# A change to a kernel

A Trainium2 kernel in raw Bass. Each change is traced through the code before it is run; then its result is given, and at the end why.

## The inputs

From the reference program:

~~~python
D_MODEL = 1024
BATCH = 1
SEQ = 256
DEPTH = 1
LRU_WIDTH = 1024
LRU_HEADS = 16
LRU_HEAD_DIM = LRU_WIDTH // LRU_HEADS
LRU_CONV = 4
LRU_C = 8.0
HYENA_WIDTH = 1024
HYENA_ORDER = 2
HYENA_CONV = 3
FILTER_EMB = 33
FILTER_BANDS = (FILTER_EMB - 1) // 2
FILTER_HIDDEN = 64
DECAY_FAST = 0.3
DECAY_SLOW = 1.5
DECAY_TARGET = 1e-2
N_BRANCHES = 2
IN_COLS = 2 * LRU_WIDTH + (HYENA_ORDER + 1) * HYENA_WIDTH + N_BRANCHES * D_MODEL
N_EXPERTS = 16
CAPACITY_FACTOR = 2
D_FF_EXPERT = 2 * D_MODEL
EPS = 1e-6
DEPTH_2 = 2
CHUNK = 64
N_MEM = 256
HEAD_DIM = 64
A_HEADS = 6
A_WIDTH = A_HEADS * HEAD_DIM
A_DECAY_LORA = 32
A_ICLR_LORA = 32
A_VRES_LORA = 32
A_GATE_LORA = 64
A_GN_EPS = 64e-5
A_PROJ = 3 * A_WIDTH + A_DECAY_LORA + A_ICLR_LORA + A_GATE_LORA
B_HEADS = 6
B_WIDTH = B_HEADS * HEAD_DIM
B_PREV_CHUNKS = 8
B_BAND = (B_PREV_CHUNKS + 1) * CHUNK
REL_MAX = 256
N_REL = CHUNK - 1 + REL_MAX + 1
C_GROUPS = 4
C_GROUP_DIM = 64
C_WIDTH = C_GROUPS * C_GROUP_DIM
X_HEADS = 4
def setup_inputs(seed=0):
    out = dict(first_inputs(seed))
    for name, value in second_inputs(seed + 1).items():
        if name != "x":
            out[name + "_2"] = value
    return out
def setup_inputs(seed=0):
    import zlib
    import numpy as np
    out = dict(_drawn_inputs(seed))
    spreads = {}
    factors = {'g_mix': 3.905,
     'lru_b_r': 8.0,
     'lru_b_i': 8.0,
     'conv_b_b': 8.0,
     'filt_b1': 5.806,
     'filt_b2': 2.816,
     'filt_freq': 8.0,
     'g_ffn': 3.399,
     'g_final': 4.459,
     'a_k_k_2': 8.0,
     'a_gn_b_2': 6.207,
     'b_q_gain_2': 5.756,
     'b_k_gain_2': 5.164,
     'norm_cross_2': 4.269,
     'norm_mem_2': 2.908,
     'x_q_gain_2': 4.378,
     'x_k_gain_2': 4.433}
    for name, (base, spread) in spreads.items():
        noise = np.random.default_rng([zlib.crc32(name.encode()), seed]).standard_normal(out[name].shape)
        drawn = base * np.exp(spread * noise) if base else spread * noise
        out[name] = __import__('jax').numpy.asarray(drawn.astype(out[name].dtype))
    for name, factor in factors.items():
        out[name] = (out[name] * factor).astype(out[name].dtype)
    return out
~~~

## The kernel

This version passes the check below. Parts that the changes do not touch are left out, as marked.

~~~python
import math
from contextlib import ExitStack
import numpy as np
import concourse.bass as bass
from concourse import mybir
F32 = mybir.dt.float32
F32R = mybir.dt.float32r
ALU = mybir.AluOpType
ACT = mybir.ActivationFunctionType
AXX = mybir.AxisListType.X
P = 128
T = 256
TT = T // P
D = 1024
KD = D // P
# ... lines 16 to 20 left out
EXPERTS, CAP, FE = 16, 32, 2048
# ... lines 22 to 35 left out
    cols, at = {}, 0
# ... lines 37 to 51 left out
    cols, at = {}, 0
# ... lines 53 to 58 left out
def constants():
# ... lines 60 to 96 left out
    tt = np.linspace(0.0, 1.0, T, dtype=f4)[:, None]
# ... lines 98 to 100 left out
    lo, hi = math.log(1e-2) / 1.5, math.log(1e-2) / 0.3
# ... lines 102 to 105 left out
    for part, first, count in (("a_x", 0, 4), ("hy_v", 8, 4), ("hy_x1", 12, 4), ("hy_x2", 16, 4),
                               ("a_gate", 4, 4), ("gates", 20, 8)):
# ... lines 108 to 111 left out
    after = []
# ... lines 113 to 127 left out
class Banks:
    def __init__(self, plan, banks, sems):
        self.banks, self.sems, self.reader, self.count, self.at = banks, sems, [], [], {}
        seen = {"act": 0, "dve": 0, None: 0}
        for g, (key, reader) in enumerate(plan):
# ... lines 133 to 137 left out
    def bank(self, key):
        return self.banks[self.at[key] % 4]
    def was_read(self, eng, key):
        g = self.at[key]
        eng.wait_ge(self.sems[self.reader[g]], self.count[g])
    def claim(self, pe, key):
        g = self.at[key]
        assert g == self.next, (key, g, self.next)
        self.next += 1
        if g >= 4 and self.reader[g - 4]:
            pe.wait_ge(self.sems[self.reader[g - 4]], self.count[g - 4])
        return self.banks[g % 4]
def dense_plan():
    plan = []
    for part, count, reader in (("a_x", 4, "dve"), ("hy_v", 4, "dve"), ("hy_x1", 4, "dve"), ("hy_x2", 4, "dve"),
                                ("a_gate", 4, "act"), ("gates", 8, "act"),
                                ("w_a_out", 4, "dve"), ("w_b_out", 4, "dve"), ("w_o", 4, "dve")):
# ... lines 155 to 167 left out
def small_plan():
    plan = []
    def add(reader, *key):
        plan.append((key, reader))
    add("act", "norm", "g_mix")
# ... lines 173 to 181 left out
    for n in range(2):
        for half in range(2):
            for tt in range(TT):
                for d in range(2):
                    add("dve", "taps", n, half, tt, d)
        for half in range(2):
            for m in range(4):
                add("act", "spec_k", n, half, m)
        for half in range(2):
            for f in range(2):
                for im in range(2):
# ... lines 193 to 204 stand in the diff
    for l in range(LAYERS):
        add("act", "norm", f"norm_ffn1{l}")
        for i in range(4):
            add("dve", "ffn1", l, i)
        add("act", "norm", f"norm_mix{l}")
        for i in range(3):
            add("act", "qk_norm", l, i)
# ... lines 212 to 234 left out
        for tt in range(TT):
# ... lines 236 to 268 left out
def program(nc, A, out):
    ctx = ExitStack()
    with ctx:
        def sb(name, shape, dt=F32):
            return ctx.enter_context(nc.sbuf_tensor(name, shape, dt))
# ... lines 274 to 278 left out
        def S(name):
            if name not in sems:
                sems[name] = ctx.enter_context(nc.semaphore(name))
            return sems[name]
# ... lines 283 to 288 left out
        sq = sb("sq", [P, KD, T])
        rstd = sb("rstd", [P, T])
        tiny = sb("tiny", [P, 64])
# ... lines 292 to 299 left out
        ctx.enter_context(nc.sbuf_tensor("scr_rest", [P, SCR - 2 * KD * T], F32))
        psd = [ctx.enter_context(nc.psum_tensor(f"psd{i}", [P, 512], F32)) for i in range(4)]
        psx = [ctx.enter_context(nc.psum_tensor(f"psx{i}", [P, 512], F32)) for i in range(4)]
        def at(kib, *shape, parts=P):
            n = math.prod(shape)
            v = scr[0:parts, int(kib * 256):int(kib * 256) + n]
            assert kib * 256 + n <= SCR
            names = " ".join("abcd"[:len(shape)])
            return v if len(shape) == 1 else v.rearrange(
                f"p ({names}) -> p {names}", **{k: s for k, s in zip("abcd", shape)})
        def pc(name, i=0, lo=0, hi=P):
            return par[lo:hi, PCOL[name] + i:PCOL[name] + i + 1]
        def cst(name, n):
            return con[:, CCOL[name]:CCOL[name] + n]
        ident, ones, bones = cst("ident", P), cst("ones", P), cst("bones", P)
        eps_col = con[:, CCOL["eps"]:CCOL["eps"] + 1]
        gneps_col = con[:, CCOL["gneps"]:CCOL["gneps"] + 1]
        plan, MOE, after = stream_plan()
        AFTER = MOE + EXPERTS * ESLOTS
        SN = {(k, i): n for n, (k, i, _, _) in enumerate(plan)}
# ... lines 320 to 335 left out
        XB = Banks(small_plan(), psx, x_read)
        def slot_of(key):
            return SN[key if key in SN else (key, key[3])]
        def d_ready(eng, key):
            eng.wait_ge(slots_done, slot_of(key) + 1)
            return DB.bank(key)
        def x_ready(eng, *key):
            eng.wait_ge(x_done, XB.at[key] + 1)
            return XB.bank(key)
# ... lines 345 to 357 left out
        def cut_ahead(cutter, key):
            n = slot_of(key)
            last = max(s for s in dense_slots if (s < MOE) == (n < MOE))
            for l in range(LAYERS):
                if n <= SN[(("mix_in", l), 10)]:
                    last = min(last, SN[(("mix_in", l), 10)])
            cutter.upto(min(dense_slots[min(dense_at[n] + 2, len(dense_slots) - 1)], last))
        def prime(cutter, key):
            cutter.upto(dense_slots[dense_at[slot_of(key)] + 1])
        def m2(bank):
            return bank[:, :].rearrange("p (m t) -> p m t", m=2)
        def tri(bank, n=P):
            return bank[:, 0:HP * n].rearrange("p (q n) -> p q n", q=HP)
        NORMS = ["g_mix", "g_ffn", "g_final"]
        for l in range(LAYERS):
            NORMS += [f"norm_ffn1{l}", f"norm_mix{l}", f"norm_cross{l}", f"norm_ffn2{l}"]
        sq_ready, h_ready = S("sq_ready"), S("h_ready")
        def x_made(eng, part, l, i):
            if part == "g_final":
                eng.wait_ge(h_ready, 4 * NORMS.index(part) + i + 1)
            elif part in ("moe_acc", "ffn1", "ffn2"):
                XB.was_read(eng, (part, i) if l is None else (part, l, i))
            else:
                DB.was_read(eng, (part if l is None else (part, l), i))
# ... lines 382 to 387 left out
        v_tok, x1_tok, x2 = at(32, TT, D), at(40, TT, D), at(48, 8, T)
        bd, lr, li, le, lh = at(56, 4, 8, P), at(72, 8, T), at(80, 8, T), at(88, 8, T), sq
        w3h, decay, taps_s, taps_d = at(56, 2, 2, 512, parts=64), at(64, TT, D), hx_at(0, TT, D), hx_at(8, TT, D)
        spec_k, spec_y = at(72, 4, D), hx_at(0, 4, D)
        fwd, inv = at(0, TT, 2 * T), at(4, 4, T)
        filt_w, zT = rstd, at(72, T, parts=33)
        gated = at(88, 8, T)
        h_tok, onehot = at(0, TT, D), at(8, TT, EXPERTS, CAP)
        weighted, PT, xs = at(12, TT, 4, CAP), at(13, T), at(14, KD, CAP)
        aff, lg, slots = at(15, TT, 16), at(15.25, TT, 16), at(15.5, TT, 16)
# ... lines 398 to 403 stand in the diff
        kv_st, k_sq, k_rs, k_gain = at(26, 512), at(28, 2, T), at(30, T), at(15.75, LAYERS, 2)
        kv = nc.dram_tensor("kv", (LAYERS, 8, P, 512), F32, kind="Internal").ap()
        sg, fa = at(0, 2, 2, T), at(4, 2, 2, T)
        fa_hi, fa_lo = (halves[:, i * 1024:(i + 1) * 1024].rearrange("p (f i t) -> p f i t", f=2, i=2) for i in (2, 3))
        ycat, pb, ts = at(0, 8, T), at(8, NPB, T), at(29, 10, T)
        al, rt, be, kt = at(39, HP, T), at(42, HP, T), at(45, HP, T), at(48, HP, T)
        rs3 = al
        rq = tiny[:, 52:64]
        v_tm, ab, bm, km = hx_at(8, TT, AW), at(85.5, 6, P), at(51, HP, P), at(57, HP, P)
        MATS = {n: [at(63 + 1.5 * (2 * i + p), HP, P) for p in range(2)] for i, n in enumerate(
# ... lines 414 to 419 left out
        yc2, spread = sq[:, 0:2, :].rearrange("p a t -> p (a t)")[:, 0:AW], at(90, 6, 64)
        sqf = sq[:, :, :].rearrange("p a t -> p (a t)")
# ... lines 422 to 429 left out
        mn_hi, mn_lo = (halves[:, i * 2048:(i + 1) * 2048].rearrange("p (k t) -> p k t", k=KD) for i in (0, 1))
        xk, xv, xq = at(64, 8, T), at(80, TT, D), at(32, 8, T)
# ... lines 432 to 435 left out
        squares_of = {g: late_sq for g in NORMS if g.startswith(("norm_ffn", "norm_mix", "norm_cross"))}
        SUMMED = [g for g in NORMS if g in squares_of]
# ... lines 438 to 441 left out
        def _(pe):
            act_halves = (h_hi, h_lo)
            def done(ins):
                ins.then_inc(x_done, 1)
            def cut(n, **kw):
                j = dense_at[n]
                pe.wait_ge(lo_cut, 2 * j + 1)
                name = list(kw)[0]
                return [w[j % 2][:, :].rearrange(f"p ({name} c) -> p {name} c", **kw) for w in (w_hi, w_lo)]
            def rest_cut(n):
                pe.wait_ge(lo_cut, 2 * dense_at[n] + 2)
            def three(o, w, a, start, stop, **kw):
# ... lines 454 to 481 stand in the diff
                by_piece = g is not None or ready is not None
                tiles = [(m, k) for k in range(KD) for m in range(2)] if by_piece else [
                    (m, k) for m in range(2) for k in range(KD)]
                for m, k in tiles:
                    if g is not None and m == 0 and k % 2 == 0:
                        pe.wait_ge(h_ready, 4 * NORMS.index(g) + k // 2 + 1)
                    if ready and m == 0 and k % 2 == 0:
                        pe.wait_ge(S(ready[0]), ready[1] + k // 2 + 1)
                    if m == 0 and k == KD // 2:
                        rest_cut(slot_of(key))
                    c = slice(m * P, (m + 1) * P)
                    first = (m, k) == (0, 0) if by_piece else k == 0
                    mm = three(b[:, m, :], [v[:, k, c] for v in w], [v[:, k, :] for v in rhs],
                               first, k == KD - 1, skip_group_check=by_piece)
                mm.then_inc(slots_done, 1)
            def ffn(which, l):
                for f in range(FSTEPS + 1):
                    if f < FSTEPS:
                        dense((which, l, "gate", f), g=f"norm_{which}{l}" if f == 0 else None)
                        if f == 0:
                            norm(f"norm_{which}{l}")
                        dense((which, l, "up", f))
                    e = f - 1
                    if f:
# ... lines 506 to 510 left out
                        def down(i, dt):
                            c = slice(dt * P, (dt + 1) * P)
                            return three(acc[dt // 2][:, dt % 2, :], [v[:, i, c] for v in w],
                                         [v[:, e % 2, i, :] for v in (fa_hi, fa_lo)],
                                         e == 0 and i == 0 and dt % 2 == 0, e == FSTEPS - 1 and i == 1,
                                         skip_group_check=True)
# ... lines 517 to 583 left out
            for n in range(2):
                pe.wait_ge(S(f"w3_in{n}"), 16)
                for half in range(2):
                    for tt in range(TT):
                        for d in range(2):
                            b = XB.claim(pe, ("taps", n, half, tt, d))
                            done(pe.matmul(b[:, :], sq[0:64, 2, tt * P:(tt + 1) * P], w3h[:, d, half, :],
# ... lines 591 to 619 left out
                            mm = pe.matmul(b[:, :], inv[:, m, tt * P:(tt + 1) * P],
                                           spec_y[:, m, half * 512:(half + 1) * 512], start=(m == 0), stop=(m == 3))
                    else:
                        for c in range(2):
                            for m in range(4):
                                mm = pe.matmul(m2(b)[:, c, :], spec_y[:, m, (2 * i + c) * P:(2 * i + c + 1) * P],
                                               inv[:, m, :], start=(m == 0), stop=(m == 3))
                    done(mm)
# ... lines 628 to 660 stand in the diff
                               skip_group_check=True)
            mm.then_inc(S("x_moved"), 1)
            pe.wait_ge(S("slotT"), 1)
            for tt in range(TT):
                mm = pe.transpose(psd[3][:, tt * 16:tt * 16 + 16], slotT[:, tt * P:(tt + 1) * P], ident[0:16, 0:16])
            mm.then_inc(S("slots_turned"), 1)
            XB.was_read(pe, ("h_tok", 1, 1))
            turn = psd[0][:, :].rearrange("p (b n) -> p b n", b=4)
# ... lines 669 to 672 left out
            def expert(pair, e, keys):
                first = e * ESLOTS
                pe.wait_ge(S("onehot"), 1)
                for k in range(KD):
                    for tt in range(TT):
                        mm = pe.matmul(psd[0][:, k * CAP:(k + 1) * CAP], h_tok[:, tt, k * P:(k + 1) * P],
# ... lines 679 to 682 left out
                for t in range(16):
                    s = first + t
                    landed(pair, s)
                    for j in range(4):
                        mm = pe.matmul(psd[t // 8][32 * j:32 * j + 32, :], xs[:, t % 8, :],
                                       e_ring[s % ERING][:, j * 512:(j + 1) * 512], start=(t % 8 == 0), stop=(t % 8 == 7),
                                       skip_group_check=True)
# ... lines 690 to 694 left out
                for tt in range(TT):
                    mm = pe.transpose(psd[1][:, tt * P:(tt + 1) * P],
# ... lines 697 to 708 left out
                for t in range(0, 8, 2):
                    for q in (t, t + 1):
                        landed(pair, first + 16 + q)
                    for half in range(2):
                        for j in range(4):
                            n, kt_ = first + 16 + t + j // 2, 2 * t + j
                            mm = pe.matmul(psd[2 + half][32 * j:32 * j + 32, :],
                                           actT[:, kt_ % 4, 32 * (kt_ // 4):32 * (kt_ // 4) + 32],
                                           down_rows(n)[:, j % 2, half * 512:(half + 1) * 512], start=(t == 0), stop=(t == 6),
                                           skip_group_check=True)
# ... lines 719 to 739 left out
            for l in range(LAYERS):
# ... lines 741 to 758 left out
                key = (("mix_in", l), 10)
# ... lines 760 to 829 left out
                def turned(tt, names):
                    for x_ in names:
# ... lines 832 to 834 left out
                        elif tt == 0:
                            pe.wait_ge(S("rw_scaled"), 4 * l + "abk".index(x_) + 1)
# ... lines 837 to 848 left out
                def from_state(b, g):
                    DB.was_read(pe, (("state", l), g - 1))
                    c = g % 4
                    for q in range(HP):
                        for p in range(2):
                            mm = pe.matmul(tri(b)[rows[p], q, c * CH:(c + 1) * CH], Xs[rows[p], g - 1, q, :],
                                           RT[rows[p], q, c * CH:(c + 1) * CH], start=False, stop=(c == 3),
                                           skip_group_check=True)
# ... lines 857 to 876 left out
                def mix_out_part(i, ks, flag, first=False, last=False):
                    key = (("mix_out", l), i)
# ... lines 879 to 1077 left out
        def _(act):
            def read(ins):
                ins.then_inc(x_read["act"], 1)
            def copy(o, i):
                return act.activation(o, i, ACT.Copy)
            def cut_weights(j, n, half):
# ... lines 1084 to 1087 left out
                act.activation(w_hi[j % 2][:, c], ring[n % RING][:, c], ACT.Copy).then_inc(hi_cut, 1)
            cutter = Cutter(act, cut_weights)
            pieces = [0]
            def cut_act(src, hi, ready=None):
# ... lines 1092 to 1096 left out
                copy(hi, src).then_inc(S("act_hi_cut"), 1)
            ffn_pieces = [0]
            def cut_acts(src, hi, pieces_=range(4), mid=None):
                for i in pieces_:
                    two = slice(2 * i, 2 * i + 2)
# ... lines 1102 to 1104 left out
            def norm(g, part=None, l=None, src=None, hi=h_hi, each=None, between=None, before_cut=None, mid=None):
                q = NORMS.index(g)
                src = x if src is None else src
                if q and part != "g_final":
                    act.wait_ge(h_ready, 4 * q)
                for i in range(4):
                    if each:
                        each(i)
                    if part:
                        x_made(act, part, l, i)
                    act.activation(sq[:, 2 * i:2 * i + 2, :], src[:, 2 * i:2 * i + 2, :],
                                   ACT.Square).then_inc(sq_ready, 1)
                if between:
                    between()
                b = x_ready(act, "norm", g)
                read(act.activation(rstd[:, :], b[:, 0:T], ACT.Sqrt, bias=eps_col, scale=1.0 / D))
                if before_cut:
                    before_cut()
                if hi is not None:
                    cut_acts(h, hi, mid=mid)
            def scaled_hi(g, i, hi):
                pieces[0] += 1
                ffn_pieces[0] += 1
                for k in (2 * i, 2 * i + 1):
                    ins = act.activation(hi[:, k, :], x[:, k, :], ACT.Copy, scale=pc(g, k))
                ins.then_inc(S("act_hi_cut"), 1)
            def late_norm(g, part, l, first, each=None, hi=h_hi):
                for i in range(4):
# ... lines 1133 to 1135 left out
                    two = slice(2 * i, 2 * i + 2)
                    scaled_hi(g, i, hi)
                    act.activation(late_sq[:, two, :], x[:, two, :], ACT.Square).then_inc(sq_ready, 1)
# ... lines 1139 to 1156 left out
            act.activation(tiny[:, 16:32], tiny[:, 0:16], ACT.Exp, scale=-1.0).then_inc(S("lam_exp"), 1)
# ... lines 1158 to 1166 left out
            def lru(d, first, second):
                if d:
                    act.wait_ge(S("lru_scan"), 1)
                for kind, (dst, bias) in enumerate(((lr, "lru_b_r"), (li, "lru_b_i"))):
                    for i in range(4):
                        b = m2(x_ready(act, "lru", d, kind, i))
                        for m in range(2):
                            c = 2 * i + m
                            ins = act.activation(dst[:, c, :], b[:, m, :], ACT.Sigmoid, bias=pc(bias, 8 * d + c))
                        read(ins)
                act.drain()
                for c in range(KD):
                    act.activation(le[:, c, :], lr[:, c, :], ACT.Exp, scale=tiny[:, 48 + 8 * d + c:49 + 8 * d + c])
                cut_ahead(cutter, first)
                act.drain()
                for c in range(KD):
                    act.activation(lr[:, c, :], lr[:, c, :], ACT.Exp, scale=tiny[:, 32 + 8 * d + c:33 + 8 * d + c])
                act.drain().then_inc(S("lru_exp"), 1)
                cut_ahead(cutter, second)
                act.wait_ge(S("lru_neg"), d + 1)
                act.activation(le[:, :, :], le[:, :, :], ACT.Sqrt, bias=1.0).then_inc(S("lru_mult"), 1)
            def gates(i):
                if i < 7:
                    cut_ahead(cutter, ("gates", i))
# ... lines 1191 to 1193 left out
            for i in range(4):
                cut_ahead(cutter, ("a_gate", i))
# ... lines 1196 to 1203 left out
            cut_ahead(cutter, ("gates", 7))
            for i in range(2):
                cut_ahead(cutter, ("w_a_out", 2 * i))
                act.wait_ge(S("filt_red"), i + 1)
                act.activation(sq[0:64, 1 + i, :], sq[0:64, 1 + i, :], ACT.Sin).then_inc(S("filt_sin"), 1)
            cut_ahead(cutter, ("w_a_out", 3))
            for tt in (0, 1):
                act.activation(decay[:, tt, :], decay[:, 1, :], ACT.Exp,
                               scale=con[:, CCOL["negt"] + tt:CCOL["negt"] + tt + 1])
                act.drain()
            act.drain().then_inc(S("decay"), 1)
            for n in range(2):
                for half in range(2):
                    for m in range(4):
                        b = x_ready(act, "spec_k", n, half, m)
                        read(copy(spec_k[:, m, half * 512:(half + 1) * 512], b[:, :]))
            cut_acts(x2, h_hi)
# ... lines 1221 to 1237 stand in the diff
                    act.wait_ge(slots_done, PAIR * pair + first + 8)
                    act.activation(sg_e, psd[0][:, :], ACT.Silu).then_inc(S("sg_e"), 1)
                    act.wait_ge(S("turned"), 2 * pair + e + 1)
                    copy(actT[:, :, :], psd[0][:, :].rearrange("p (b n) -> p b n", b=4)).then_inc(S("actT"), 1)
                    act.wait_ge(S("kv_made"), 2 * pair + e + 1)
                    if keys:
                        act.activation(k_sq, m2(psd[0]), ACT.Square).then_inc(S("k_squared"), 1)
                    act.wait_ge(S("kv_stage_free"), 32 * pair + 16 * e + 16)
                    copy(kv_st, psd[0][:, :]).then_inc(S("kv_read"), 1)
                    act.wait_ge(slots_done, PAIR * pair + first + ESLOTS)
                    copy(ye[:, 0, :], psd[2][:, :]).then_inc(S("ye_ready"), 1)
                    if keys:
                        act.wait_ge(S("k_summed"), 2 * pair + e + 1)
                        act.activation(k_rs, psd[1][:, 0:T], ACT.Sqrt, bias=eps_col,
                                       scale=1.0 / 256).then_inc(S("k_root"), 1)
# ... lines 1253 to 1261 left out
            norm("g_final", "moe_acc", hi=None)
            for l in range(LAYERS):
# ... lines 1264 to 1272 left out
                for i in range(11):
                    cut_ahead(cutter, (("mix_in", l), i))
                    if 5 <= i < 8:
                        DB.was_read(act, (("mix_in", l), i))
                        act.activation(sq[:, 2 * i - 10:2 * i - 8, :], pb[:, 2 * i:2 * i + 2, :],
                                       ACT.Square).then_inc(S("qk_sq"), 1)
                    if i == 8:
                        b = x_ready(act, "qk_norm", l, 0)
                        read(act.activation(rq, b[:, 0:12], ACT.Sqrt, bias=eps_col, scale=1.0 / 64))
                        for n in range(2):
                            b = m2(x_ready(act, "qk_norm", l, 1 + n))
                            read(act.activation(rs3[:, 2 * n:2 + n, :], b[:, 0:2 - n, :], ACT.Sqrt, bias=eps_col,
                                                scale=1.0 / 64))
# ... lines 1286 to 1288 left out
                for hd in range(6):
                    act.wait_ge(S("score_max"), 6 * l + hd + 1)
                    for it, (lo_, hi_) in enumerate(((0, P), (P, AW))):
                        act.activation(prob[:, hd, lo_:hi_], prob[:, hd, lo_:hi_], ACT.Exp,
                                       bias=tiny[:, 2 * hd + it:2 * hd + it + 1],
                                       accum_out=tiny[:, 12 + 2 * hd + it:13 + 2 * hd + it])
# ... lines 1295 to 1302 left out
                for m in range(2):
                    ins = act.activation(ycat[:, 6 + m, :], b[:, m, :], ACT.Copy, scale=pc(f"c_pool_scale{l}", m))
                read(ins)
                act.wait_ge(S("kk_raw"), l + 1)
                act.activation(sq[:, 0:3, :], kk, ACT.Square).then_inc(S("kk_sq"), 1)
# ... lines 1308 to 1312 left out
                for kind, (dst, bias) in enumerate(((rt, "a_w0"), (aa, "a_a0"), (gg, None))):
                    for i in range(2):
                        b = m2(x_ready(act, "lora", l, kind, i))
                        for m in range(2 if i == 0 else 1):
                            j = 2 * i + m
                            ins = copy(dst[:, j, :], b[:, m, :]) if bias is None else act.activation(
                                dst[:, j, :], b[:, m, :], ACT.Sigmoid, bias=pc(f"{bias}{l}", j))
                        read(ins)
                if l:
                    b = x_ready(act, "vdown", l)
                    read(copy(vtmp, b[0:32, 0:T]))
                    for i in range(2):
                        b = m2(x_ready(act, "vup", l, i))
                        for m in range(2 if i == 0 else 1):
                            j = 2 * i + m
                            ins = act.activation(yy[:, j, :], b[:, m, :], ACT.Sigmoid, bias=pc("a_v0", j))
# ... lines 1329 to 1331 left out
                act.activation(e3, be[:, :, :], ACT.Exp, scale=-rate).then_inc(S("decay_exp"), 1)
                act.activation(e2, kt[:, :, :], ACT.Exp, scale=rate).then_inc(S("decay_exp"), 1)
                act.activation(e1, kt[:, :, :], ACT.Exp, scale=-rate).then_inc(S("decay_exp"), 1)
# ... lines 1335 to 1345 left out
                def gn_square(tt):
                    act.wait_ge(S("y_mean"), 2 * l + tt + 1)
                    act.activation(yc2.rearrange("p (q t) -> p q t", q=HP), yy[:, :, tt * P:(tt + 1) * P],
                                   ACT.Square).then_inc(S("yc_sq"), 1)
                def gn_root(tt):
                    b = x_ready(act, "var", l, tt)
                    read(act.activation(tiny[:, 6 * tt:6 * tt + 6], b[:, 0:6], ACT.Sqrt, bias=gneps_col,
                                        scale=1.0 / 64))
                for x_ in "akv":
                    turned(0, x_)
                for tt in range(TT):
                    for name, dst in (("P2", "P2"), ("P2T", "P2T"), ("P4", "P4"), ("P4T", "P4T"), ("P8", "P2"),
# ... lines 1358 to 1369 left out
                        if tt == 0 and name == "P4T":
                            copy(h_hi[:, 3:8, :], ycat[:, 3:8, :]).then_inc(S("mix_rest_hi"), 1)
# ... lines 1372 to 1379 left out
                def mix_hi(tt):
                    tok = slice(tt * P, (tt + 1) * P)
                    act.wait_ge(S("mix_made"), 2 * l + tt + 1)
                    copy(h_hi[:, 0:3, tok], ycat[:, 0:3, tok]).then_inc(S("mix_hi"), 1)
# ... lines 1384 to 1387 left out
                late_norm(f"norm_cross{l}", "mix_out", l, (("x_q", l), 0),
                          each=lambda i: cut_ahead(cutter, (("mix_out", l), i)) if i < 3 else None, hi=mn_hi)
                for i in range(4):
                    cut_ahead(cutter, (("x_q", l), i))
                    DB.was_read(act, (("x_q", l), i))
                    act.activation(sqq[:, 2 * i:2 * i + 2, :], xq[:, 2 * i:2 * i + 2, :],
                                   ACT.Square).then_inc(S("x_sq"), 1)
                b = x_ready(act, "xnorm", l, "q", 0)
                read(act.activation(rq[:, 0:8], b[:, 0:8], ACT.Sqrt, bias=eps_col, scale=1.0 / 256))
                for hd in range(4):
                    act.wait_ge(S("xscore_max"), 4 * l + hd + 1)
                    for it in range(TT):
                        j = 2 * hd + it
                        act.activation(xprob[:, j, :], xprob[:, j, :], ACT.Exp, bias=tiny[:, j:j + 1],
                                       accum_out=tiny[:, 12 + j:13 + j])
# ... lines 1403 to 1407 left out
                late_norm(f"norm_ffn2{l}", "x_o", l, ("ffn2", l, "gate", 0),
                          each=lambda i: cut_ahead(cutter, (("x_o", l), i)) if i < 3 else None)
                ffn("ffn2", l)
        @block.vector
        def _(dve):
            def read(ins):
                ins.then_inc(x_read["dve"], 1)
            def dread(ins):
                ins.then_inc(d_read["dve"], 1)
# ... lines 1417 to 1430 left out
            def low(src, hi, lo, i, flag):
                two = slice(2 * i, 2 * i + 2)
                cut_act(src[:, two, :], hi[:, two, :], lo[:, two, :]).then_inc(S(flag), 1)
            def cut_acts(src, flag=None, pieces_=range(4)):
                dve.drain().then_inc(S("act_made"), len(pieces_))
                for i in pieces_:
                    two = slice(2 * i, 2 * i + 2)
# ... lines 1438 to 1440 left out
            def norm(g, dst=None, src=None, halves_=(h_hi, h_lo), before_cut=None, mid=None):
                src = x if src is None else src
                XB.was_read(dve, ("norm", g))
                dve.reciprocal(rstd[:, :], rstd[:, :])
                dve.drain()
                dst = h if dst is None else dst
                if before_cut:
                    before_cut()
                for i in range(5):
                    if i < 4:
                        for k in (2 * i, 2 * i + 1):
                            ins = dve.scalar_tensor_tensor(out=dst[:, k, :], in0=src[:, k, :], scalar=pc(g, k),
                                                           in1=rstd[:, :], op0=ALU.mult, op1=ALU.mult)
                        ins.then_inc(S("act_made") if halves_ else h_ready, 1)
                    if i and halves_:
                        two = slice(2 * i - 2, 2 * i)
                        cut_act(dst[:, two, :], *(v[:, two, :] for v in halves_)).then_inc(h_ready, 1)
                if mid:
                    mid()
            def scaled_low(g, i, hi, lo):
                pieces[0] += 1
                dve.wait_ge(S("act_hi_cut"), pieces[0])
                for k in (2 * i, 2 * i + 1):
                    ins = dve.scalar_tensor_tensor(out=lo[:, k, :], in0=x[:, k, :], scalar=pc(g, k),
                                                   in1=hi[:, k, :].bitcast(F32), op0=ALU.mult, op1=ALU.subtract)
                ins.then_inc(h_ready, 1)
# ... lines 1467 to 1534 left out
            def conv(b, dst, taps, centre, w, bias):
                b = m2(b)
                order = [centre] + [j for j in range(taps) if j != centre]
                for j in order:
                    o = j - centre
                    for m in range(2):
                        if o == 0:
                            ins = dve.tensor_scalar(dst[m], b[:, m, :], w(j, m), bias(m), ALU.mult, ALU.add)
                        else:
                            a0, a1 = max(0, -o), T - max(0, o)
                            ins = dve.scalar_tensor_tensor(out=dst[m][:, a0:a1], in0=b[:, m, a0 + o:a1 + o],
# ... lines 1546 to 1597 left out
            for i in range(4):
                two = slice(2 * i, 2 * i + 2)
                tt_(le[:, two, :], le[:, two, :], ga[:, two, :], ALU.mult).then_inc(S("act_made"), 1)
# ... lines 1601 to 1630 left out
            for n in range(2):
# ... lines 1632 to 1646 left out
                for half in range(2):
                    XB.was_read(dve, ("spec_k", n, half, 3))
                    cs = slice(half * 512, (half + 1) * 512)
# ... lines 1650 to 1662 left out
                for i in range(4):
                    b = x_ready(dve, "inv", n, i)
                    if n == 0:
                        tt, cs = i % 2, slice((i // 2) * 512, (i // 2 + 1) * 512)
# ... lines 1667 to 1672 left out
            for i in range(4):
                cut_ahead(cutter, ("w_b_out", i))
                b = m2(d_ready(dve, ("w_b_out", i)))
                two = slice(2 * i, 2 * i + 2)
                dread(tt_(sq[:, two, :], b, gs[:, KD + 2 * i:KD + 2 * i + 2, :], ALU.mult))
                dve.drain()
                tt_(gated[:, two, :], gated[:, two, :], sq[:, two, :], ALU.add).then_inc(S("act_made"), 1)
                low(gated, mn_hi, mn_lo, i, "merged")
            for i in range(4):
                cut_ahead(cutter, ("w_o", i))
# ... lines 1683 to 1689 stand in the diff
            read(tt_(lg, b, tiny[:, 4:6].unsqueeze(2).broadcast_to([P, TT, 16]), ALU.subtract))
            dve.drain().then_inc(S("lg_shift"), 1)
            dve.wait_ge(S("aff_exp"), 1)
            dve.reciprocal(tiny[:, 2:4], tiny[:, 0:2])
            dve.drain()
            tt_(aff, aff, tiny[:, 2:4].unsqueeze(2).broadcast_to([P, TT, 16]), ALU.mult)
# ... lines 1696 to 1707 stand in the diff
            dve.tensor_tensor_scan(slotT, ones16, msk, 0.0, ALU.mult, ALU.add)
            dve.drain()
            tt_(slotT, slotT, msk, ALU.mult)
            dve.drain().then_inc(S("slotT"), 1)
            dve.wait_ge(S("slots_turned"), 1)
            dve.tensor_copy(slots, psd[3][:, 0:32].rearrange("p (t e) -> p t e", t=TT))
            dve.drain()
            for tt in range(TT):
                tt_(onehot[:, tt, :, :], cst("iota", CAP).unsqueeze(1).broadcast_to([P, EXPERTS, CAP]),
                    slots[:, tt, :].unsqueeze(2).broadcast_to([P, EXPERTS, CAP]), ALU.is_equal)
            dve.drain().then_inc(S("onehot"), 1)
            XB.was_read(dve, ("norm_mem",))
            dve.reciprocal(rmem, rmem).then_inc(S("mem_root"), 1)
# ... lines 1721 to 1723 left out
            def expert(pair, e, keys):
                first = MOE + e * ESLOTS
                dve.wait_ge(S("xs_made"), 2 * pair + e + 1)
                dve.tensor_copy(xs[:, :, :].rearrange("p k c -> p (k c)"), psd[0][:, 0:T]).then_inc(S("xs_ready"), 1)
                for tt in range(TT):
                    tt_(weighted[:, tt, :, :],
                        onehot[:, tt, bass.ds(2 * pair + e, 1), :].broadcast_to([P, 4, CAP]),
                        aff[:, tt, bass.ds(2 * pair + e, 1)].unsqueeze(2).broadcast_to([P, 4, CAP]), ALU.mult)
# ... lines 1732 to 1734 left out
                tt_(act_e, psd[1][:, :], sg_e, ALU.mult).then_inc(S("act_e"), 1)
                dve.wait_ge(S("PT_made"), 2 * pair + e + 1)
                dve.tensor_copy(PT, psd[1][:, 0:T]).then_inc(S("PT_ready"), 1)
                dve.wait_ge(slots_done, PAIR * pair + first + ESLOTS)
                dve.tensor_copy(ye[:, 1, :], psd[3][:, :]).then_inc(S("ye_ready"), 1)
                if keys:
                    dve.wait_ge(S("k_root"), 2 * pair + e + 1)
                    dve.reciprocal(k_rs, k_rs)
                    dve.drain()
                    dve.wait_ge(S("kv_read"), 2 * pair + e + 1)
                    for m in range(2):
                        c = slice(m * T, (m + 1) * T)
# ... lines 1747 to 1757 left out
            for l in range(LAYERS):
# ... lines 1759 to 1852 left out
                def masked(tt, name, n=64):
                    for p in range(2):
                        b = tri(x_ready(dve, name, l, tt, p), n)
                        for dst, mk in {"A": (("Aoff", "off32"), ("A", "low16")), "AT": (("AT", "up16"),),
                                        "BT": (("BT", "up32"),), "CT": (("CT", "upi32"),),
                                        "DT": (("DT", "upi32"),)}[name]:
                            ins = tt_(MATS[dst][p], b, mask(mk, n), ALU.mult)
# ... lines 1860 to 1893 left out
                def bonus():
                    for i in range(2):
                        b, m = m2(x_ready(dve, "bonus", l, 0, i)), 2 - i
                        two = slice(2 * i, 2 * i + m)
# ... lines 1898 to 1908 left out
                for tt in range(TT):
# ... lines 1910 to 1924 left out
                    if tt == 0:
                        for j in range(HP):
                            ins = dve.scalar_tensor_tensor(out=bonus_in[:, j, :], in0=r_[:, j, :],
                                                           scalar=pc(f"a_r_k{l}", j), in1=k_[:, j, :], op0=ALU.mult,
                                                           op1=ALU.mult)
                        ins.then_inc(S("rk_ready"), 1)
# ... lines 1931 to 1962 left out
                def evict(part, i):
# ... lines 1964 to 1966 left out
                    two = slice(2 * i, 2 * i + 2)
# ... lines 1968 to 2007 left out
        def _(pool):
            def load(dst, src, flag):
                pool.dma_start(dst, src).then_inc(S(flag), 16)
            def sum_squares(g):
                s, q = squares_of.get(g, sq), 4 * NORMS.index(g)
                pool.wait_ge(sq_ready, q + 2)
                pool.tensor_tensor(s[:, 0:2, :], s[:, 0:2, :], s[:, 2:4, :], ALU.add)
                pool.wait_ge(sq_ready, q + 4)
# ... lines 2016 to 2038 left out
            for i in range(4):
                two = mem[:, 2 * i:2 * i + 2, :]
# ... lines 2041 to 2045 left out
            pool.drain().then_inc(S("mem_squared"), 1)
# ... lines 2047 to 2104 left out
        def _(sp):
            def slot(n, src, words=SLOT):
                if n >= RING:
                    sp.wait_ge(lo_cut, 2 * (n - RING + 1))
                sp.dma_start(ring[n % RING][:, 0:words], src).then_inc(land[n % RING], 16)
            sp.dma_start(x[:, :, :], A["xT"].rearrange("(k p) t -> p k t", p=P)).then_inc(S("x_in"), 16)
            sp.dma_start(con[:, :], A["consts"]).then_inc(S("con_in"), 16)
            sp.dma_start(par[:, :], A["params"]).then_inc(S("par_in"), 16)
            for n, (_, _, name, i) in enumerate(plan):
                slot(n, A[name][i])
            def expert_slot(s, pair):
# ... lines 2116 to 2123 left out
                sp.dma_start(dst, src).then_inc(e_land[s % ERING], 16)
            for s in range(ERING):
                if s == ERING_SCR:
                    sp.wait_ge(S("z_cut"), 1)
                elif s == ERING_SCR + 5:
                    sp.wait_ge(S("merged"), 4)
                elif ERING_RING <= s < ERING_RING + RING:
                    sp.wait_ge(lo_cut, 2 * (MOE - RING + s - ERING_RING + 1))
                elif s == ERING_CUT:
                    sp.wait_ge(slots_done, MOE - 1)
                elif s == ERING_CUT + 2:
                    sp.wait_ge(slots_done, MOE)
                expert_slot(s, 0)
# ... lines 2137 to 2142 stand in the diff
                    sp.wait_ge(slots_done, PAIR * pair + (MOE + s - ERING + 1))
                    expert_slot(s, pair)
                    if s == 16 + ERING - 1:
                        sp.wait_ge(S("kv_made"), 2 * pair + 1)
                        kv_slot(1, pair)
                    if s == ESLOTS + 16 + ERING - 1:
                        sp.wait_ge(S("kv_made"), 2 * pair + 2)
                        kv_slot(0, pair + 1)
            for s in range(ERING, PAIR):
                sp.wait_ge(slots_done, PAIR * (EXPERTS // 2 - 1) + MOE + s - ERING + 1)
                expert_slot(s, EXPERTS // 2 - 1)
                if s == 16 + ERING - 1:
                    sp.wait_ge(S("kv_made"), EXPERTS - 1)
                    kv_slot(1, EXPERTS // 2 - 1)
            for m, (_, _, name, (l, i)) in enumerate(after):
                n = AFTER + m
                if m < RING:
                    sp.wait_ge(slots_done, FREE + ERING_RING + m + 1)
                else:
                    sp.wait_ge(lo_cut, 2 * (dense_at[n - RING] + 1))
# ... lines 2163 to 2169 left out
                sp.dma_start(dst, src).then_inc(land[n % RING], 16)
            x_made(sp, "ffn2", LAYERS - 1, 3)
            sp.dma_start(out.rearrange("(k p) t -> p k t", p=P), x[:, :, :]).then_inc(S("out_stored"), 16)
            sp.wait_ge(S("out_stored"), 16)
# ... lines 2174 to 2212 left out
        "w_o": tiles(a["w_o"][0]),
# ... lines 2214 to 2242 left out
~~~

## The check

Each version is built for the chip and then run in the instruction-level simulator with its race detector on. The run must end, and the outputs must be finite and agree with the reference within bounds. A version can fail by a data race, a semaphore race, a deadlock, NaN or inf, wrong values, a read of memory that it has not written, or a refusal by the build. The simulator fills memory that was never written with NaN and refuses most reads of bytes that still belong to an earlier tile. The race detector takes semaphore waits and drains, with what follows from them, as order. Queue order serves between TensorE's matmuls and transposes, except in the row-tile case below; on another engine it does not order a compute instruction's write after an earlier compute instruction's read, whatever the distance. It also counts as data races, when nothing orders them, two engines on one PSUM bank and 32-partition quadrant, reads included; two matmuls from different row tiles of one tiling mode into one bank and quadrant; and two Pool instructions in which different Q7 cores both read or both write the same 16 partitions, the cores being counted from each operand's start partition. A wait on an engine's compute instruction covers its earlier compute instructions. Most reads of SBUF or PSUM bytes last written under another tensor's name are refused, padding included.

## Change 1, to the kernel above

~~~diff
--- before.py
+++ after.py
@@ -193,12 +193,12 @@
                     add("dve", "spec_u", n, half, f, im)
         for i in range(4):
             add("dve", "inv", n, i)
-    add("act", "norm", "g_ffn")
-    add("act", "norm_mem")
+    add("act", "token_sq")
     add("dve", "router")
     for tt in range(TT):
         for i in range(2):
             add("act", "h_tok", tt, i)
+    add("act", "norm_mem")
     for i in range(4):
         add("dve", "moe_acc", i)
     add("act", "norm", "g_final")
@@ -398,6 +398,7 @@
         sg_e, act_e, actT, ye = at(16, 512), at(18, 512), at(20, 4, P), at(22, 2, 512)
         wk, msk, slotT, ones16 = (at(26 + i, T, parts=16) for i in range(4))
         top8 = at(30, 8, parts=16)
+        router_sq, token_rs = at(32, KD, T), tiny[:, 6:8]
         wr = v_first[:, 0, 0:KD * EXPERTS].rearrange("p (k e) -> p k e", k=KD)
         mem, mem_sq, rmem = at(40, KD, T), at(22, 2, 2, T), at(31, T)
         mem_n, kv_w = (x, sq), at(32, SLOT)
@@ -454,28 +455,37 @@
                 for i, (u, v) in enumerate(((0, 0), (0, 1), (1, 0))):
                     mm = pe.matmul(o, w[u], a[v], start=start and i == 0, stop=stop and i == 2, **kw)
                 return mm
-            def norm(g, first=0, last=4):
+            def norm(g):
                 q = NORMS.index(g)
-                b = XB.bank(("norm", g)) if first else XB.claim(pe, ("norm", g))
+                b = XB.claim(pe, ("norm", g))
                 if g in SUMMED:
                     pe.wait_ge(squares_summed, SUMMED.index(g) + 1)
                     for k in range(2):
                         mm = pe.matmul(b[:, 0:T], ones, squares_of.get(g, sq)[:, k, :], start=(k == 0), stop=(k == 1))
                     done(mm)
                     return
-                for k in range(2 * first, 2 * last):
+                for k in range(KD):
                     if k % 2 == 0:
                         pe.wait_ge(sq_ready, 4 * q + k // 2 + 1)
-                    mm = pe.matmul(b[:, 0:T], ones, squares_of.get(g, sq)[:, k, :], start=(k == 0), stop=(k == KD - 1),
-                                   skip_group_check=True)
-                if last == 4:
+                    mm = pe.matmul(b[:, 0:T], ones, squares_of.get(g, sq)[:, k, :], start=(k == 0), stop=(k == KD - 1))
+                done(mm)
+            def route(i):
+                q = NORMS.index("g_ffn")
+                s, b = (XB.bank((n,)) if i else XB.claim(pe, (n,)) for n in ("token_sq", "router"))
+                pe.wait_ge(sq_ready, 4 * q + i + 1)
+                for k in (2 * i, 2 * i + 1):
+                    for tt in range(TT):
+                        mm = pe.matmul(s[:, tt:tt + 1], router_sq[:, k, tt * P:(tt + 1) * P], ones[:, 0:1],
+                                       start=(k + tt == 0), stop=(k == KD - 1), skip_group_check=True)
+                if i == 3:
                     done(mm)
-            def then_norm(key, g, ready, rhs=act_halves):
-                for i in range(4):
-                    dense((key, i), rhs, ready=None if i else ready)
-                    if i > 1:
-                        norm(g, i - 2, i - 1)
-                norm(g, 2)
+                pe.wait_ge(h_ready, 4 * q + i + 1)
+                for k in (2 * i, 2 * i + 1):
+                    for tt in range(TT):
+                        mm = pe.matmul(b[:, tt * 16:tt * 16 + 16], h[:, k, tt * P:(tt + 1) * P], wr[:, k, :],
+                                       start=(k + tt == 0), stop=(k == KD - 1), skip_group_check=True)
+                if i == 3:
+                    done(mm)
             def dense(key, rhs=act_halves, g=None, ready=None):
                 b = m2(DB.claim(pe, key))
                 w = cut(slot_of(key), k=KD)
@@ -628,33 +638,32 @@
             pe.wait_ge(S("z_cut"), 1)
             for i in range(4):
                 dense(("w_b_out", i))
-            then_norm("w_o", "g_ffn", ("merged", 0), (mn_hi, mn_lo))
-            b = XB.claim(pe, ("norm_mem",))
-            pe.wait_ge(S("mem_squared"), 1)
-            for i in range(2):
-                mm = pe.matmul(b[:, 0:T], ones, mem_sq[:, 0, i, :], start=(i == 0), stop=(i == 1))
-            done(mm)
-            b = XB.claim(pe, ("router",))
             pe.wait_ge(S("wr_in"), 16)
-            for tt in range(TT):
-                for k in range(KD):
-                    if tt == 0 and k % 2 == 0:
-                        pe.wait_ge(h_ready, 4 * NORMS.index("g_ffn") + k // 2 + 1)
-                    mm = pe.matmul(b[:, tt * 16:tt * 16 + 16], h[:, k, tt * P:(tt + 1) * P], wr[:, k, :],
-                                   start=(k == 0), stop=(k == KD - 1))
-            done(mm)
-            for tt in range(TT):
+            for i in range(4):
+                dense(("w_o", i), (mn_hi, mn_lo), ready=None if i else ("merged", 0))
+                if i > 1:
+                    route(i - 2)
+            route(2)
+            route(3)
+            def token_rows(tt):
                 for i in range(2):
                     b = XB.claim(pe, ("h_tok", tt, i))
                     for c in range(4):
                         mm = pe.transpose(b[:, c * P:(c + 1) * P], h[:, 4 * i + c, tt * P:(tt + 1) * P], ident)
                     done(mm)
+            token_rows(0)
             for i in range(4):
                 DB.claim(pe, ("moe", i))
             pe.wait_ge(S("aff"), 1)
             for tt in range(TT):
                 mm = pe.transpose(psd[2][0:16, tt * P:(tt + 1) * P], aff[:, tt, :], ident)
             mm.then_inc(S("aff_turned"), 1)
+            token_rows(1)
+            b = XB.claim(pe, ("norm_mem",))
+            pe.wait_ge(S("mem_squared"), 1)
+            for i in range(2):
+                mm = pe.matmul(b[:, 0:T], ones, mem_sq[:, 0, i, :], start=(i == 0), stop=(i == 1))
+            done(mm)
             acc = [m2(XB.claim(pe, ("moe_acc", i))) for i in range(4)]
             for k in range(KD):
                 mm = pe.matmul(acc[k // 2][:, k % 2, :], ident, x[:, k, :], start=(k % 2 == 0), stop=False,
@@ -1221,17 +1230,27 @@
             for i in range(4):
                 cut_ahead(cutter, ("w_b_out", i))
                 cut_acts(gated, mn_hi, (i,))
-            norm("g_ffn", "w_o", hi=None, each=lambda i: cut_ahead(cutter, ("w_o", i)))
-            b = x_ready(act, "norm_mem")
-            read(act.activation(rmem, b[:, 0:T], ACT.Sqrt, bias=eps_col, scale=1.0 / D))
+            for i in range(4):
+                cut_ahead(cutter, ("w_o", i))
+                x_made(act, "w_o", None, i)
+                two = slice(2 * i, 2 * i + 2)
+                act.activation(router_sq[:, two, :], x[:, two, :], ACT.Square).then_inc(sq_ready, 1)
+                if i == 2:
+                    act.activation(tiny[:, 8:9], eps_col, ACT.Sqrt)
+            b = x_ready(act, "token_sq")
+            read(act.activation(token_rs, b[:, 0:2], ACT.Sqrt, bias=eps_col, scale=1.0 / D))
             act.wait_ge(S("lg_shift"), 1)
             for tt in range(TT):
-                act.activation(aff[:, tt, :], lg[:, tt, :], ACT.Exp, accum_out=tiny[:, tt:tt + 1])
+                act.activation(aff[:, tt, :], lg[:, tt, :], ACT.Exp, scale=token_rs[:, tt:tt + 1],
+                               accum_out=tiny[:, tt:tt + 1])
             act.drain().then_inc(S("aff_exp"), 1)
             for tt in range(TT):
                 for i in range(2):
                     b = x_ready(act, "h_tok", tt, i)
-                    read(copy(h_tok[:, tt, i * 512:(i + 1) * 512], b[:, :]))
+                    read(act.activation(h_tok[:, tt, i * 512:(i + 1) * 512], b[:, :], ACT.Copy,
+                                        scale=token_rs[:, tt:tt + 1]))
+            b = x_ready(act, "norm_mem")
+            read(act.activation(rmem, b[:, 0:T], ACT.Sqrt, bias=eps_col, scale=1.0 / D))
             act.drain().then_inc(S("kv_stage_free"), 16)
             def expert(pair, e, keys):
                     first = MOE + e * ESLOTS
@@ -1683,7 +1702,12 @@
                 b = m2(d_ready(dve, ("w_o", i)))
                 two = slice(2 * i, 2 * i + 2)
                 dread(tt_(x[:, two, :], b, x[:, two, :], ALU.add))
-            norm("g_ffn", halves_=None)
+                dve.drain()
+                for k in (2 * i, 2 * i + 1):
+                    ins = dve.tensor_scalar(h[:, k, :], x[:, k, :], pc("g_ffn", k), None, ALU.mult)
+                ins.then_inc(h_ready, 1)
+            XB.was_read(dve, ("token_sq",))
+            dve.reciprocal(token_rs, token_rs)
             b = x_ready(dve, "router")[:, 0:32].rearrange("p (t e) -> p t e", t=TT)
             dve.tensor_reduce(tiny[:, 4:6], b, AXX, ALU.max)
             dve.drain()
@@ -1696,12 +1720,12 @@
             dve.drain().then_inc(S("aff"), 1)
             dve.memset(ones16, 1.0)
             dve.wait_ge(S("aff_turned"), 1)
-            dve.tensor_copy(wk, psd[2][0:16, 0:T])
-            for _ in range(CAP // 8):
-                dve.drain()
-                dve.max(top8, wk)
-                dve.drain()
-                dve.match_replace(wk, top8, wk, -1.0)
+            for n in range(CAP // 8):
+                left = wk if n else psd[2][0:16, 0:T]
+                dve.drain()
+                dve.max(top8, left)
+                dve.drain()
+                dve.match_replace(wk, top8, left, -1.0)
             dve.drain()
             dve.tensor_scalar(msk, wk, 0.0, None, ALU.is_lt)
             dve.drain()
@@ -2137,6 +2161,7 @@
             def kv_slot(l, j):
                 sp.dma_start(kv_w, A["x_wkv"][l, bass.ds(j, 1), :, :].rearrange("a p c -> (a p) c")).then_inc(
                     S("kv_w_landed"), 16)
+            XB.was_read(sp, ("token_sq",))
             kv_slot(0, 0)
             with sp.Fori(0, EXPERTS // 2 - 1) as pair:
                 for s in range(ERING, PAIR + ERING):
~~~

### Trace

1. Hunks in order.
- Plan: `("norm","g_ffn")` becomes `token_sq`; `norm_mem` moves behind the four `h_tok` entries; touches `psx` banks and `x_read` counts.
- Layout: `router_sq = at(32, KD, T)` (32 to 40 KiB of `scr`), `token_rs = tiny[:, 6:8]`.
- PE: `norm` loses its pieces, `then_norm` goes, `route(i)` is added (`sq_ready`, `h_ready`, two banks).
- PE: `w_o` loop with `route`, `token_rows(0)`, `aff` transposes, `token_rows(1)`, `norm_mem`.
- ACT: squares into `router_sq`, a Sqrt into `tiny[:, 8:9]`, Sqrt into `token_rs`, Exp and Copy scaled by `token_rs`, `rmem` later.
- DVE: `h = x * g_ffn` per piece, reciprocal of `token_rs`.
- DVE: first `max` and `match_replace` read `psd[2]` directly.
- SP: `XB.was_read(sp, ("token_sq",))` before `kv_slot(0, 0)`.

2. Claim order. Let g be the index of `token_sq`. Plan: g token_sq, g+1 router, g+2..g+5 h_tok, g+6 norm_mem, g+7..g+10 moe_acc. PE claims in `route(0)` g and g+1, `token_rows(0)` g+2, g+3, `token_rows(1)` g+4, g+5, then g+6, then the four accumulators. The assert in `claim` holds. Entry count is 7 before and after, so later banks keep their numbers. `done` order: token_sq then router inside `route(3)`, then g+2 onward, matching `x_ready`. ACT reads token_sq, four h_tok, norm_mem, in plan order.

3. Can a claim wait form a cycle? g+2 and g+3 wait on `inv` readers, done earlier. g+4 waits for the ACT Sqrt of g; g+5 for the DVE `read(tt_(lg, ...))`; g+6 for the copy of h_tok(0,0), which follows `aff_exp` on ACT. `aff_exp` needs `lg_shift`, which needs only g+1. PE waits on `aff` after `token_rows(0)`; DVE raises it after `aff_exp`. DVE later waits `XB.was_read(dve, ("norm_mem",))` after `onehot`; PE has issued `norm_mem` before `slotT` is awaited. No cycle forms.

4. The `w_o` pipeline. PE: dense 0, 1, 2, `route(0)`, dense 3, `route(1)`, `route(2)`, `route(3)`. With q = 1, `route(0)` waits `sq_ready >= 5` and `h_ready >= 5`. ACT square 0 follows `x_made(act, "w_o", None, 0)`, which needs only dense 0; DVE raises `h_ready` in trip 0. `route(3)` waits for 8 and 8. The removed ACT and DVE `norm` gave four increments each; the new loops give four each, so `g_final` (q = 2, waits `h_ready >= 8`) is unchanged. The interleaving of `cut_ahead` and `x_made` is that of the removed `each`.

5. PSUM accumulation in `route`. Only k = 0, tt = 0 has `start`. The Trainium skill, "PSUM — Partial Sum Buffer", states that the first matmul clears the bits of the whole bank on the quadrants written, and a later group on disjoint columns overwrites where bits are clear. All matmuls write 128 partitions; tt = 1 uses column 1 of `s` and columns 16 to 31 of `b`. They overwrite at k = 0, then add through k = 7. `s` and `b` are consecutive plan entries, hence different banks; `dense` writes `psd`. Shapes: stationary [128, 128], moving [128, 1] or [128, 16]. The sums are right.

6. Who else holds 32 to 40 KiB? `v_tok` earlier and `kv_w` later, then `ts`, `al` and `xq` in the layers. `v_tok` belongs to the Hyena stage: the `w_o` result read by DVE follows `merged`, `w_b_out` and `z_cut`, and ACT squares only after `DB.was_read` on it. The lines using `v_tok` are left out. `mem` starts at 40 KiB, no overlap. `kv_slot(0, 0)` writes `kv_w` over `router_sq`: is PE done reading? The new SP wait covers the ACT Sqrt, which waited on `x_done` for the last `router_sq` matmul. That closes it. An expert ring slot in `scr` at 32 KiB would collide with `kv_w` too; its definition is left out.

7. Writes of `h` moved earlier, into the `w_o` loop. Who read `h` last? `dense` reads the halves, and for `w_o` `mn_hi`/`mn_lo`, views of `halves`. The first write of `h` follows `d_ready(dve, ("w_o", 0))`, which covers all earlier PE work, including reads of `hx_at` views. The definitions of `h` and `hx_at` are left out. The read of `x` after the add has `dve.drain()` between. ACT and DVE both only read `x` in SBUF afterwards.

8. `token_rs`. ACT writes it; DVE waits `was_read(dve, ("token_sq",))`, rewrites it in place; `dve.drain().then_inc(S("lg_shift"), 1)` follows, and ACT waits `lg_shift` before the Exp and the Copies. The next DVE instruction, `tensor_reduce(tiny[:, 4:6], ...)`, touches other columns; `tiny[:, 0:2]` and `[2:4]` are also apart. Later writers of columns 6 to 8 come after `act.drain()` before `kv_stage_free`.

9. The dummy Sqrt writes `tiny[:, 8:9]`, reading the loaded `eps_col`. Was column 8 read earlier without order? `act.activation(tiny[:, 16:32], tiny[:, 0:16], ACT.Exp, ...)` read it; several `act.drain()` calls in `lru` lie between. The same drains cover columns 6 and 7. DVE uses of these columns during the Hyena stage are in lines left out; the Sqrt into `token_rs` is ordered after all of them through `h_ready`/`d_read`, and column 8 through `x_made(..., 2)`.

10. Arithmetic. Logits l come from x·g; true logits are l·r with r = 1/sqrt(mean square + eps) > 0. `lg = l - max`, Exp with `scale` r gives exp(r·l − r·max), exponent at most 0. `token_rs[:, tt]` is per token on partitions, like `lg[:, tt, :]` and `h_tok[:, tt, :]`. Copy with a pointer scale is a legal ACTIVATE form. Results match the reference.

11. Top-k from PSUM. `dve.max(top8, psd[2][0:16, 0:T])` follows `aff_turned`; one PSUM input each for `max` and `match_replace`; the PSUM page says the inputs of the match pairs do not count against the one-input limit. The output is SBUF `wk`, fully written in trip 0 and read in trips 1 to 3, drains between. Does another engine touch `psd[2]` meanwhile? `token_rows(1)`, `norm_mem` and `acc` use `psx`; PE next writes `psd[3]` after `slotT`, raised after the loop.

12. Moved `norm_mem`. `mem_sq` (22 to 26 KiB) is read later by PE, still before `ye` is written; `wk` starts at 26 KiB. `rmem` at 31 KiB: Sqrt, then the DVE wait, unchanged. `moe_acc` 3 (g+10) now waits for that Sqrt. `h_tok` completion for the experts: `XB.was_read(pe, ("h_tok", 1, 1))` remains. Removed waits: `act.wait_ge(h_ready, 4)`, long met, and the `rstd` chain, no longer written here. The wait on `wr_in` moved ahead of `route(0)`.

13. Weighing. No printed line shows a fault. The riskiest new access is the `kv_w` DMA over `router_sq`, closed by `XB.was_read(sp, ("token_sq",))`; next the scale reads of `token_rs`, closed by `lg_shift`. Residual risk lies in overlaps defined in lines left out. The version should pass.

Verdict before the run: it passes the check (chance of passing: 80 in 100).

### Result

The version passed the check. It also gave the right result on a Trainium2 chip.

## Why change 1 passed

A near version failed with a data race:

~~~text
PsumBankConflict: PSUM bank conflict (core 0): Activation READ(psx3) and the earlier PE WRITE(psx3) both use PSUM bank 7, partitions 0-31, and nothing orders them: the earlier instruction is PE instruction #2154 and engine Activation is only synchronized with PE instructions through #2150.
Prior Instruction I-2455 :  PE Matmult out=[dt.float32@psx3_set+16:[[512, 128], [1, 16]]] in=[dt.float32@v_first_set+112:[[768, 128], [1, 16]], dt.float32@sq_set+1920:[[2048, 128], [1, 128]]] start_tensor_calc=False stop_tensor_calc=True tile_size=(128, 128) tile_position=(0, 0)  update:S[small_done]++1
[cut]
~~~

From that version to this one (the hunks that bear on the fault; 2 others are left out):

~~~diff
--- before.py
+++ after.py
@@ -194,4 +194,5 @@
         for i in range(4):
             add("dve", "inv", n, i)
+    add("act", "token_sq")
     add("dve", "router")
     for tt in range(TT):
@@ -471,17 +472,17 @@
             def route(i):
                 q = NORMS.index("g_ffn")
-                b = XB.bank(("router",)) if i else XB.claim(pe, ("router",))
+                s, b = (XB.bank((n,)) if i else XB.claim(pe, (n,)) for n in ("token_sq", "router"))
                 pe.wait_ge(sq_ready, 4 * q + i + 1)
                 for k in (2 * i, 2 * i + 1):
                     for tt in range(TT):
-                        mm = pe.matmul(b[:, 32 + tt:33 + tt], router_sq[:, k, tt * P:(tt + 1) * P], ones[:, 0:1],
+                        mm = pe.matmul(s[:, tt:tt + 1], router_sq[:, k, tt * P:(tt + 1) * P], ones[:, 0:1],
                                        start=(k + tt == 0), stop=(k == KD - 1), skip_group_check=True)
                 if i == 3:
-                    mm.then_inc(S("token_squares"), 1)
+                    done(mm)
                 pe.wait_ge(h_ready, 4 * q + i + 1)
                 for k in (2 * i, 2 * i + 1):
                     for tt in range(TT):
                         mm = pe.matmul(b[:, tt * 16:tt * 16 + 16], h[:, k, tt * P:(tt + 1) * P], wr[:, k, :],
-                                       start=False, stop=(k == KD - 1), skip_group_check=True)
+                                       start=(k + tt == 0), stop=(k == KD - 1), skip_group_check=True)
                 if i == 3:
                     done(mm)
@@ -1237,7 +1238,6 @@
                 if i == 2:
                     act.activation(tiny[:, 8:9], eps_col, ACT.Sqrt)
-            act.wait_ge(S("token_squares"), 1)
-            act.activation(token_rs, XB.bank(("router",))[:, 32:34], ACT.Sqrt, bias=eps_col,
-                           scale=1.0 / D).then_inc(S("token_root"), 1)
+            b = x_ready(act, "token_sq")
+            read(act.activation(token_rs, b[:, 0:2], ACT.Sqrt, bias=eps_col, scale=1.0 / D))
             act.wait_ge(S("lg_shift"), 1)
             for tt in range(TT):
~~~

The easiest place to break is the PSUM bank of the per-token sums of squares. In `route(3)` PE finishes the sums, then issues four more router matmuls after `pe.wait_ge(h_ready, 4 * q + i + 1)`. ACT reads the sums as soon as they are signalled, so its read can overlap those matmuls in time.

`add("act", "token_sq")` keeps this right: it gives the sums their own plan entry directly before `router`, and `self.banks[g % 4]` puts consecutive entries in different banks. ACT reads `s` after `x_ready(act, "token_sq")`, and no later matmul of `route` writes `s`.

The near version summed into `b[:, 32 + tt:33 + tt]` of the router bank and waited only on `token_squares`, raised before the last router matmuls. The message matches: ACT is synchronized through #2150, the write is #2154, four later, a 16-column output at `psx3_set+16` with weights at `v_first_set+112`, that is k = 7, tt = 1. The message is cut before it prints the reader; the ACT read of that bank in the diff is the Sqrt of columns 32:34, which follows the wait on `token_squares`.

The deciding rule is in the message and in the Trainium skill, "PSUM — Partial Sum Buffer": two engines on one bank and quadrant collide even at disjoint columns, which on trn2 raises an error and corrupts reads. The near version on a chip: not run.

The trace in hindsight. Step 5 decided it: "`s` and `b` are consecutive plan entries, hence different banks". It used this for the written-bits and never tested the ACT Sqrt against the last router matmuls, the risk the near run shows; step 13 ranked other accesses as riskiest.

Step 2's count stands: norm, norm_mem, router and four h_tok make 7, and token_sq, router, four h_tok and norm_mem make 7. Step 3 is false in saying that `lg_shift` "needs only g+1": DVE first waits `XB.was_read(dve, ("token_sq",))`, the ACT Sqrt of g. That Sqrt precedes `act.wait_ge(S("lg_shift"), 1)` on ACT, so the conclusion that no cycle forms still holds.

Steps 6, 7 and 9 rested on left-out lines (`v_tok`, `h`, `hx_at`, the expert ring, DVE uses of `tiny`); the pass settles those for the simulator.

To carry over. When a change adds a second matmul result that another engine reads early, check whether TensorE still writes the same PSUM bank and quadrant after the signal that reader waits on. Disjoint columns do not protect; a separate bank or a wait on the bank's last matmul does.
